# A change to a kernel

A Trainium2 kernel in Tile. Each change is traced through the code before it is run; then its result is given, and at the end why.

## The inputs

From the reference program:

~~~python
D_MODEL = 1024
BATCH = 1
SEQ = 2048
DEPTH = 2
EPS = 1e-6
D_LRU = 384
LRU_HEADS = 6
LRU_HEAD_DIM = D_LRU // LRU_HEADS
CONV_WIDTH = 4
LRU_C = 8.0
MLA_HEADS = 6
QK_NOPE_DIM = 64
QK_ROPE_DIM = 32
V_HEAD_DIM = 64
D_MLA = MLA_HEADS * V_HEAD_DIM
Q_LORA_RANK = 384
KV_LORA_RANK = 256
ROPE_BASE = 10000.0
Q_BLOCK = 128
POOL_WINDOWS = (2, 4, 8, 16)
POOL_GROUP_DIM = 64
D_POOL = POOL_GROUP_DIM * len(POOL_WINDOWS)
D_MIX = D_LRU + D_MLA + D_POOL
IN_SIZES = (D_LRU, D_LRU, Q_LORA_RANK, KV_LORA_RANK, QK_ROPE_DIM, D_MLA, D_POOL, D_POOL)
D_IN = sum(IN_SIZES)
kernel_name = "hybrid_lru_mla_pool_trunk"
_drawn_inputs = setup_inputs
def setup_inputs(seed: int = 0) -> dict:
    key = jax.random.key(seed)
    ks = jax.random.split(key, 20)
    def nrm(k, shape, scale):
        return scale * jax.random.normal(k, shape, jnp.float32)
    u = jax.random.uniform(ks[9], (DEPTH, D_LRU), jnp.float32, minval=0.9, maxval=0.999)
    s = u ** (1.0 / LRU_C)
    lru_lambda = jnp.log(s) - jnp.log1p(-s)
    return {
        "x": nrm(ks[0], (BATCH, SEQ, D_MODEL), 1.0),
        "norm_g": 1.0 + nrm(ks[1], (DEPTH, D_MODEL), 0.02),
        "w_in": nrm(ks[2], (DEPTH, D_MODEL, D_IN), D_MODEL ** -0.5),
        "conv_w": nrm(ks[3], (DEPTH, CONV_WIDTH, D_LRU), CONV_WIDTH ** -0.5),
        "conv_b": nrm(ks[4], (DEPTH, D_LRU), 0.01),
        "w_rg": nrm(ks[5], (DEPTH, LRU_HEADS, LRU_HEAD_DIM, LRU_HEAD_DIM), LRU_HEAD_DIM ** -0.5),
        "b_rg": nrm(ks[6], (DEPTH, D_LRU), 0.01),
        "w_ig": nrm(ks[7], (DEPTH, LRU_HEADS, LRU_HEAD_DIM, LRU_HEAD_DIM), LRU_HEAD_DIM ** -0.5),
        "b_ig": nrm(ks[8], (DEPTH, D_LRU), 0.01),
        "lru_lambda": lru_lambda,
        "q_norm_g": 1.0 + nrm(ks[10], (DEPTH, Q_LORA_RANK), 0.02),
        "w_uq": nrm(ks[11], (DEPTH, Q_LORA_RANK, MLA_HEADS * (QK_NOPE_DIM + QK_ROPE_DIM)), Q_LORA_RANK ** -0.5),
        "kv_norm_g": 1.0 + nrm(ks[12], (DEPTH, KV_LORA_RANK), 0.02),
        "w_ukv": nrm(ks[13], (DEPTH, KV_LORA_RANK, MLA_HEADS * (QK_NOPE_DIM + V_HEAD_DIM)), KV_LORA_RANK ** -0.5),
        "w_pool": nrm(ks[14], (DEPTH, len(POOL_WINDOWS), POOL_GROUP_DIM, POOL_GROUP_DIM), POOL_GROUP_DIM ** -0.5),
        "pool_scale": 1.0 + nrm(ks[15], (DEPTH, D_POOL), 0.1),
        "w_out": nrm(ks[16], (DEPTH, D_MIX, D_MODEL), D_MIX ** -0.5),
        "final_norm_g": 1.0 + nrm(ks[17], (D_MODEL,), 0.02),
    }
def setup_inputs(seed=0):
    import zlib
    import numpy as np
    out = dict(_drawn_inputs(seed))
    spreads = {}
    factors = {'norm_g': 3.911,
     'b_rg': 8.0,
     'b_ig': 8.0,
     'q_norm_g': 8.0,
     'kv_norm_g': 8.0,
     'final_norm_g': 2.876}
    for name, (base, spread) in spreads.items():
        noise = np.random.default_rng([zlib.crc32(name.encode()), seed]).standard_normal(out[name].shape)
        drawn = base * np.exp(spread * noise) if base else spread * noise
        out[name] = __import__('jax').numpy.asarray(drawn.astype(out[name].dtype))
    for name, factor in factors.items():
        out[name] = (out[name] * factor).astype(out[name].dtype)
    return out
~~~

## The kernel

This version passes the check below. Parts that the changes do not touch are left out, as marked.

~~~python
import numpy as np
import concourse.bacc as bacc
import concourse.bass as bass
import concourse.tile as tile
from concourse import mybir
from concourse.bass_utils import run_bass_kernel_spmd
F32 = mybir.dt.float32
F32R = mybir.dt.float32r
F16 = mybir.dt.float16
BF16 = mybir.dt.bfloat16
I32 = mybir.dt.int32
AF = mybir.ActivationFunctionType
ALU = mybir.AluOpType
AX = mybir.AxisListType
PSUM = bass.MemoryType.PSUM
DRAM = bass.MemoryType.DRAM
L = 2
D = 1024
S = 2048
C = 512
NC = S // C
KD = D // 128
EPS = 1e-6
LN64 = float(np.log(64.0))
QK_SCALE = float(96.0 ** -0.5)
NZW = 6
LASTC = ((0, 256), (256, 512))
RATES = (6, 5, 4)
WARM = 34
PT = 4
YG = 3
NL = 15
BANKS = {"mm": 3, "ax": 2, "sm": 1, "po": 1, "su": 1}
PAR = {}
NPAR = 0
# ... lines 36 to 38 left out
RUNITS = [((0, c), (1, c)) for c in range(NC)] + [((2, c), (2, c + 1)) for c in range(0, NC, 2)]
MAGIC = float(0x5F3759DF)
def body(nc, tc, a, ctx):
    pool = lambda name, side, **kw: tc.tile_pool(name=name, bufs=1, side=side, reuse_waits="tile", **kw)
    cst = ctx.enter_context(pool("cst", "left"))
    big = ctx.enter_context(pool("big", "left"))
    zwp = ctx.enter_context(pool("zwp", "left"))
    tp = ctx.enter_context(pool("tp", "left"))
    psum = ctx.enter_context(tc.tile_pool(name="psum", bufs=1, space=PSUM))
    dram = ctx.enter_context(tc.tile_pool(name="dram", bufs=1, space=DRAM))
    zwt = [zwp.tile([128, 3 * 2048], F16, name=f"zw{i}") for i in range(2)]
    def T(name):
        return tp.tile([128, 512], F32, tag="t", bufs=7, name=name)
    def PS(tag, name):
        return psum.tile([128, 512], F32, tag=tag, bufs=BANKS[tag], name=name)
    def dbg(key, shape):
        if key in a:
            return a[key]
        return dram.tile(shape, F32, name=key)
    idh = cst.tile([128, 128], F16, name="idh")
    idb = cst.tile([128, 128], BF16, name="idb")
    mkk = cst.tile([128, 128], BF16, name="mkk")
    mkq = cst.tile([128, 512], BF16, name="mkq")
    ones = cst.tile([128, 128], F32, name="ones")
    on16 = cst.tile([128, 32], F16, name="on16")
    junk = cst.tile([128, 512], BF16, name="junk")
    tiny = cst.tile([128, 2], F32, name="tiny")
    gp = cst.tile([128, L, 3, 4], F32, name="gp")
    par = cst.tile([128, NPAR], F32, name="par")
    gs = cst.tile([128, L, KD], F32, name="gs")
    hsc = cst.tile([128, L, 2], F32, name="hsc")
    hinv = cst.tile([128, L], F32, name="hinv")
    gsq = cst.tile([128, L], F32, name="gsq")
    def view(name, *shape):
        o, n = PAR[name]
        v = par[:, o : o + n]
        if len(shape) == 2:
            return v.rearrange("p (a b) -> p a b", a=shape[0])
        if len(shape) == 3:
            return v.rearrange("p (a b c) -> p a b c", a=shape[0], b=shape[1])
        return v
    ng, prm, kg, qg = view("ng", L, KD), view("prm", L, 3, 8), view("kg", L, 2), view("qg", L, 3)
    pscl, fg, rcnt = view("pscl", L, 2), view("fg", KD), view("rcnt", 2, 17)
    nc.vector.memset(ones[:], 1.0)
    nc.vector.memset(on16[:], 1.0)
    nc.vector.memset(tiny[:, 0:1], 1e-30)
    nc.vector.memset(tiny[:, 1:2], LN64)
    nc.vector.memset(mkq[:], 0.0)
    def masks():
        idf = T("idf")
        nc.sync.dma_start(idf[:, 0:384], a["masks"])
        nc.vector.tensor_copy(idh[:], idf[:, 0:128])
        nc.vector.tensor_copy(idb[:], idf[:, 0:128])
        nc.vector.tensor_copy(mkq[:, 384:512], idf[:, 128:256])
        nc.vector.tensor_copy(mkk[:], idf[:, 256:384])
# ... lines 94 to 102 left out
        nc.scalar.activation(e_, w_, AF.Exp, scale=-1.0)
# ... lines 104 to 119 left out
    def step(item):
        try:
            item[0] = clock[0] + max(1, next(item[1]))
        except StopIteration:
            side.remove(item)
    def spawn(gen):
        item = [clock[0], gen]
        side.append(item)
        step(item)
    def tick():
        clock[0] += 1
        for item in list(side):
            if item[0] <= clock[0]:
                step(item)
    def pow2(ss, out):
        hb = tp.tile([128, 2], I32, tag="p2h", bufs=4, name="hb")
        o = out.bitcast(I32)
        if ss.shape[1] > 1:
            nc.vector.tensor_reduce(out[:, 0:1], ss, AX.X, ALU.add)
            ss = out[:, 0:1]
        nc.vector.tensor_scalar(o[:, 0:1], ss.bitcast(I32), 24, None, ALU.logical_shift_right)
        nc.vector.tensor_scalar(hb[:, 0:1], o[:, 0:1], -1.0, 203.0, ALU.mult, ALU.add)
        nc.vector.tensor_scalar(hb[:, 1:2], o[:, 0:1], 51.0, None, ALU.add)
        nc.vector.tensor_scalar(o, hb[:], 23, None, ALU.logical_shift_left)
    def gains():
        ps = PS("sm", "pp")
        for l in range(L):
            nc.scalar.activation(junk[:, 0:KD], ng[:, l, :], AF.Square, accum_out=gsq[:, l : l + 1])
        nc.tensor.matmul(ps[:, 0:L], ones[:], gsq[:], start=True, stop=True)
        for l in range(L):
            pow2(ps[:, l : l + 1], hsc[:, l, :])
            nc.vector.tensor_scalar(gs[:, l, :], ng[:, l, :], hsc[:, l, 0:1], 2.0 ** -4, ALU.mult, ALU.mult)
            nc.vector.tensor_scalar(hinv[:, l : l + 1], hsc[:, l, 1:2], 2.0 ** 4, None, ALU.mult)
    def small(name, n=2, dt=F32, bufs=4):
        return cst.tile([128, n], dt, tag=name, bufs=bufs, name=name)
    def prep(srcs, gains, outs, sc, tag="sm", done=None):
        raws = []
        ssq = tp.tile([128, 8], F32, tag="ssq", bufs=4, name="ssq")
# ... lines 158 to 164 left out
        for i, (raw, r, kp, n) in enumerate(raws):
            if gains is not None:
                nc.gpsimd.tensor_tensor(r, r, gains[i].unsqueeze(2).broadcast_to([128, kp, n]), ALU.mult)
            nc.scalar.activation(
                junk[:, 0 : kp * n], raw[:, 0 : kp * n], AF.Square, accum_out=ssq[:, i : i + 1]
            )
        yield 1
        ps = PS(tag, "pp")
        n = len(raws)
        nc.tensor.matmul(ps[:, 0:n], ones[:], ssq[:, 0:n], start=True, stop=True)
        pow2(ps[:, 0:n], sc)
        for (raw, r, kp, n), (hi, lo) in zip(raws, outs):
            nc.scalar.activation(hi, r, AF.Copy, scale=sc[:, 0:1])
            nc.vector.scalar_tensor_tensor(lo, r, sc[:, 0:1], hi, ALU.mult, ALU.subtract)
        if done is not None:
            done()
    def rsqrt_compact(psrc, n, post):
        tr = T("tr")
        w = psrc.shape[1]
        nc.vector.transpose(tr[:, 0:w], psrc)
        v = tp.tile([128, w // 32], F32, tag="rv", bufs=3, name="rv")
        y = tp.tile([128, w // 32], F32, tag="ry", bufs=8, name="ry")
        t = tp.tile([128, w // 32], F32, tag="rt", bufs=3, name="rt")
        nc.vector.tensor_scalar(
            v[:], tr[:, 0:w].rearrange("p (b j) -> p b j", j=32)[:, :, 0], 1.0 / n, EPS, ALU.mult, ALU.add
        )
        nc.vector.tensor_scalar(t[:].bitcast(I32), v[:].bitcast(I32), 1, None, ALU.logical_shift_right)
        nc.vector.tensor_scalar(
            y[:].bitcast(I32), t[:].bitcast(I32), -1.0, MAGIC, ALU.mult, ALU.add
        )
        for i in range(3):
            nc.vector.tensor_tensor(t[:], y[:], y[:], ALU.mult)
            nc.vector.scalar_tensor_tensor(t[:], t[:], -0.5, v[:], ALU.mult, ALU.mult)
            nc.vector.scalar_tensor_tensor(y[:], t[:], 1.5, y[:], ALU.add, ALU.mult)
        if post != 1.0:
            nc.vector.tensor_scalar(y[:], y[:], post, None, ALU.mult)
        return y
    def spread(y, rb):
        nc.vector.transpose(
            rb.rearrange("p (b j) -> p b j", j=32), y[:].unsqueeze(2).broadcast_to([128, y.shape[1], 32])
        )
    ydr = [dbg(f"y{l}", [KD, 128, S]) for l in range(L)]
    sgd = [dbg(f"sg{l}", [3, 128, S]) for l in range(L)]
    krd = [dram.tile([NC, 32, 2, C], F16, name=f"kr{l}") for l in range(L)]
    wodr = [dram.tile([KD, 128, 2, KD, 128], F16, name=f"wo{l}") for l in range(L)]
    xdr = [dbg(f"x{l}", [KD, 128, S]) for l in range(L)]
    PASSES = ((0, 0), (0, 1), (1, 0))
    CS = [slice(c * C, (c + 1) * C) for c in range(NC)]
    swap = [(i + 16) % 32 for i in range(32)]
    def layer_start(l, rinv):
        zt = pool("zt", "right")
        st = {"l": l, "zw": {}, "zt": zt, "zp": zt.__enter__(), "x": a["xT"] if l == 0 else xdr[l - 1]}
        hab = [big.tile([128, 2, KD, S // 2], F16, tag=t, name="h" + t) for t in "AB"]
        st["h"] = lambda i, k, c: hab[c // 2][:, i, k, C * (c % 2) : C * (c % 2) + C]
        def LT(name, dt=F32):
            return st["zp"].tile([128, 528], dt, tag="l", bufs=NL, name=name)
        st["LT"] = LT
        def hstage(c, pace, room=None):
# ... lines 223 to 229 left out
            if l == 0:
                na = 1 if c else 2
                accs = [LT("acc")[:, 0:C] for _ in range(na)] if room is None else [room[-1]]
                for k in range(KD):
# ... lines 234 to 238 left out
                    else:
                        sq = LT("sq")[:, 0:C] if c == 0 else T("sq")[:]
                    nc.scalar.activation(sq, xs[k], AF.Square)
                    if k >= na:
                        nc.vector.tensor_tensor(acc, acc, sq, ALU.add)
                    if pace and k == 3 and c and room is None:
                        yield 1
                ps = PS("sm", "pn")
                for n, acc in enumerate(accs):
                    nc.tensor.matmul(ps[:], ones[:], acc, start=n == 0, stop=n == na - 1)
                y = rsqrt_compact(ps[:], D, 1.0)
            else:
                y = rinv[c]
            rb = LT("rb")[:, 0:C]
            spread(y, rb)
            for k in range(KD):
                eng = nc.vector if k % 2 else nc.gpsimd
# ... lines 256 to 263 left out
    ZSETS = ((0, 3, 15, 16, 17), (1, 4, 11, 13), (2, 5, 12, 14), (6, 7), (8, 9, 10))
    ZORDER = tuple(m for z in ZSETS for m in z)
    def zweight(st, m, tag="sm"):
        l = st["l"]
        x = ZORDER.index(m) % NZW
# ... lines 269 to 271 left out
        def done():
            nc.vector.tensor_tensor(sc[:, 2:3], sc[:, 1:2], hinv[:, l : l + 1], ALU.mult)
            nc.vector.tensor_scalar(sc[:, 3:4], sc[:, 2:3], 0.5, None, ALU.mult)
# ... lines 275 to 284 left out
    def zgroup(st, m, c):
        w, sc = st["zw"][m]
        zbank[0] += 1
        ps = PS(("mm", "mm", "po", "mm", "su")[zbank[0] % 5], "zps")
        n = 0
        for k in range(KD):
            for i, j in PASSES:
                nc.tensor.matmul(
                    ps[:], w[:, i, k, :], st["h"](j, k, c), start=n == 0, stop=n == 3 * KD - 1
                )
                n += 1
        return ps, sc
    def layer(st):
        l = st["l"]
        last = l + 1 == L
        LT = st["LT"]
# ... lines 301 to 304 left out
        lsa = mq.tile([128, 11, 528], F32, tag="cqh", name="lsa")
        lsb = mp.tile([128, 7, 528], F32, tag="ckh", name="lsb")
        ssy = cst.tile([128, NC, KD], F32, tag="ssy", bufs=2, name="ssy")
        def emit_y(y, k, c):
            nc.sync.dma_start(ydr[l][k, :, CS[c]], y)
            nc.scalar.activation(junk[:], y, AF.Square, accum_out=ssy[:, c, k : k + 1])
# ... lines 311 to 323 left out
        gws = []
        def lru_weights():
            for j in range(3):
                gr = T("gr")
                g3 = gr[:, 0:256].rearrange("p (g m) -> p g m", g=2)
                nc.sync.dma_start(g3, a["wg"][l, j])
                gw = mq.tile([128, 2, 2, 128], F32R, tag="wq", bufs=3, name="gw")
                nc.scalar.activation(gw[:, 0], g3, AF.Copy)
                nc.vector.tensor_tensor(gw[:, 1], g3, gw[:, 0].bitcast(F32), ALU.subtract)
                gws.append(gw)
        halo = cst.tile([128, 3, 4], F32, tag="halo", bufs=1, name="halo")
        nc.vector.memset(halo[:], 0.0)
        def scratch(c, n):
            x = 6 * (c % 2) + n
            return lsa[:, x, 0:C] if x < 11 else lsb[:, x - 11, 0:C]
        def lru_in(j, c, ps, sc):
            za, xa = lsb[:, 1 + c % 2, :], scratch(c, 0)
            nc.vector.tensor_copy(za[:, 0:3], halo[:, j, 0:3])
            nc.scalar.activation(za[:, 3 : 3 + C], ps[:], AF.Copy, scale=sc[:, 2:3])
            nc.vector.tensor_copy(halo[:, j, 0:3], za[:, C : C + 3])
            nc.scalar.activation(xa, za[:, 0:C], AF.Identity, scale=prm[:, l, j, 0:1], bias=prm[:, l, j, 4:5])
            for t in range(1, 4):
                nc.vector.scalar_tensor_tensor(
                    xa, za[:, t : t + C], prm[:, l, j, t : t + 1], xa, ALU.mult, ALU.add
                )
            xh, xl = LT("xh", F32R), LT("xl", F32R)
            nc.scalar.activation(xh[:, 0:C], xa, AF.Copy)
            nc.vector.tensor_tensor(xl[:, 0:C], xa, xh[:, 0:C].bitcast(F32), ALU.subtract)
            yield YG
            tr, ti, tt, eh = (scratch(c, n) for n in (1, 2, 3, 4))
            for g, t_ in ((0, tr), (1, ti)):
                pg = PS("ax", "pg")
                for n, (i, q) in enumerate(PASSES):
                    nc.tensor.matmul(
                        pg[:], gws[j][:, i, g, :], (xh, xl)[q][:, 0:C], start=n == 0, stop=n == 2
                    )
                nc.scalar.activation(t_, pg[:], AF.Tanh, scale=0.5, bias=gp[:, l, j, g : g + 1])
            nc.scalar.activation(eh, tr, AF.Exp, scale=gp[:, l, j, 2:3], bias=gp[:, l, j, 2:3])
            nc.scalar.activation(tt, tr, AF.Tanh, scale=gp[:, l, j, 3:4], bias=gp[:, l, j, 3:4])
            nc.vector.scalar_tensor_tensor(eh, eh, 1.0, tt, ALU.add, ALU.mult)
            nc.vector.scalar_tensor_tensor(tr, eh, 2.0, eh, ALU.subtract, ALU.mult)
            nc.vector.tensor_scalar(tt, eh, -1.0, 1.0, ALU.mult, ALU.add)
            nc.vector.scalar_tensor_tensor(ti, ti, 1.0, xa, ALU.add, ALU.mult)
            yield 1
            nc.scalar.activation(tr, tr, AF.Sqrt, scale=-1.0, bias=tiny[:, 0:1])
        def lru_out(j, c, ps, sc):
            sg = scratch(c, 5)
            nc.scalar.activation(sg, ps[:], AF.Tanh, scale=sc[:, 3:4])
            nc.vector.scalar_tensor_tensor(sg, sg, 1.0, ps[:], ALU.add, ALU.mult)
            yield YG + 1
            tr, ti, tt, hsn = (scratch(c, n) for n in (1, 2, 3, 4))
            nc.vector.scalar_tensor_tensor(ti, tr, 0.5, ti, ALU.mult, ALU.mult)
            nc.vector.tensor_tensor_scan(hsn, tt, ti, halo[:, j, 3:4], ALU.mult, ALU.add)
            nc.vector.tensor_copy(halo[:, j, 3:4], hsn[:, C - 1 : C])
            nc.vector.scalar_tensor_tensor(sg, sg, sc[:, 3:4], hsn, ALU.mult, ALU.mult)
            emit_y(sg, j, c)
        pws = {}
        H = 15
        def pool_weights(j):
            gr = T("gr")
            nc.sync.dma_start(gr[:, 0:128], a["wp"][l, j])
            pw = LT("pw", F32R)[:, 0:256].rearrange("p (i m) -> p i m", i=2)
            nc.scalar.activation(pw[:, 0], gr[:, 0:128], AF.Copy)
            nc.vector.tensor_tensor(pw[:, 1], gr[:, 0:128], pw[:, 0].bitcast(F32), ALU.subtract)
            prev = tp.tile([128, 16], F32, tag="phalo", bufs=2, name="prev")
            nc.vector.memset(prev[:], 0.0)
            pws[j] = (pw, prev)
        pg_ = {}
        def pool_in(j, c, ps, sc):
# ... lines 393 to 409 left out
            if c == 0:
                nc.vector.tensor_tensor(sb[:, H : H + 16], sb[:, H : H + 16], rcnt[:, j, 0:16], ALU.mult)
            pf = sa[:, 0:C]
            nc.vector.scalar_tensor_tensor(pf, sb[:, H:e], rcnt[:, j, 16:17], zc[:, H:e], ALU.mult, ALU.subtract)
            xh, xl = LT("xh", F32R), LT("xl", F32R)
            nc.scalar.activation(xh[:, 0:C], pf, AF.Copy)
            nc.vector.tensor_tensor(xl[:, 0:C], pf, xh[:, 0:C].bitcast(F32), ALU.subtract)
            yield 3
            pg = PS("ax", "pg")
            for n, (i, q) in enumerate(PASSES):
                nc.tensor.matmul(pg[:], pw[:, i, :], (xh, xl)[q][:, 0:C], start=n == 0, stop=n == 2)
            sg, yf, done = pg_[j, c]
            nc.vector.scalar_tensor_tensor(sg, sg, yf[:, 0:1], pg[:], ALU.mult, ALU.mult)
            emit_y(sg, 6 + j, c)
        def pool_gate(j, c, ps, sc):
            sg = LT("sg")[:, 0:C]
            nc.scalar.activation(sg, ps[:], AF.Tanh, scale=sc[:, 3:4])
            nc.vector.scalar_tensor_tensor(sg, sg, 1.0, ps[:], ALU.add, ALU.mult)
            yf = small("yf", 1, bufs=4)
            nc.vector.tensor_tensor(yf[:], sc[:, 3:4], pscl[:, l, j : j + 1], ALU.mult)
            pg_[j, c] = (sg, yf, None)
            return
            yield
        hats = {}
        lat = {}
        def latent(kind, i, c, ps, sc):
            n = 2 if kind == "k" else 3
            if kind not in hats:
                nm = "ckh" if kind == "k" else "cqh"
                hats[kind] = (mp if kind == "k" else mq).tile([128, 2, n, S], F16, tag=nm, name=nm)
# ... lines 440 to 445 left out
            else:
                sq = LT("sq")[:, 0:C]
                nc.scalar.activation(sq, raw, AF.Square)
                nc.vector.tensor_tensor(lat[kind, c][1], lat[kind, c][1], sq, ALU.add)
            raws, acc = lat[kind, c]
            raws.append(raw)
            if i < n - 1:
                return
            yield 2
            pn = PS("sm", "pn")
            nc.tensor.matmul(pn[:], ones[:], acc, start=True, stop=True)
            y = rsqrt_compact(pn[:], 128 * n, 512.0)
            rb = acc
            spread(y, rb)
            for i, r in enumerate(raws):
                nc.vector.tensor_tensor(r, r, rb, ALU.mult)
                nc.scalar.activation(hat[:, 0, i, CS[c]], r, AF.Copy)
                nc.vector.tensor_tensor(hat[:, 1, i, CS[c]], r, hat[:, 0, i, CS[c]], ALU.subtract)
                yield 1
        wr = mp.tile([128, 2, KD, 32], F16, tag="wr", name="wr")
        krt = mp.tile([128, 2, 512], F16, tag="krt", name="krt")
# ... lines 467 to 493 left out
        wk = mp.tile([128, 2, 2, 384], F16, name="wk")
        wv = mp.tile([128, 2, 2, 384], F16, name="wv")
# ... lines 496 to 516 left out
        def value_weights():
            yield from prep(
                [a["wukv"][l, :, i : i + 1, 384:768] for i in range(2)],
                [kg[:, l, i : i + 1] for i in range(2)],
                [(wv[:, 0, i : i + 1, :], wv[:, 1, i : i + 1, :]) for i in range(2)],
                vsc[:],
            )
            nc.vector.tensor_scalar(gbf[:], gbf[:], 4.0, vsc[:, 1:2], ALU.mult, ALU.mult)
        def query_weights():
            ks = (slice(0, 2), slice(2, 3))
            for _ in range(3):
                wq.append(mq.tile([128, 2, 3, 192], F16, tag="wq", bufs=3, name="wq"))
# ... lines 529 to 537 left out
        def attn_gate(j, c, ps, sc):
            sg = LT("sg")[:, 0:C]
            nc.scalar.activation(sg, ps[:], AF.Tanh, scale=sc[:, 3:4])
            nc.vector.scalar_tensor_tensor(sg, sg, 1.0, ps[:], ALU.add, ALU.mult)
            nc.sync.dma_start(sgd[l][j, :, CS[c]], sg)
            if c == 0:
                nc.vector.tensor_copy(gbf[:, j : j + 1], sc[:, 3:4])
            return
            yield
        kq = []
        def head_tiles(p, where, tag):
            t = where.tile([128, 2, 4, S], F16, tag=tag, name=f"kq{p}")
            kq.append(t)
            nc.gpsimd.memset(t[96:97, :, 0, :], 32768.0)
            for h in range(2):
                for i in range(2):
                    nc.sync.dma_start(
                        t[64:96, h, i, :].rearrange("r (c x) -> r c x", c=NC), krd[l][:, :, i, :].rearrange("c r x -> r c x")
                    )
        def split64(p, i, c, ps, scale):
            t = tp.tile([128, 2, 512], F16, tag="t", bufs=7, name="pq")
            nc.scalar.activation(t[:, 0, :], ps[:], AF.Copy, scale=scale)
            nc.vector.scalar_tensor_tensor(t[:, 1, :], ps[:], scale, t[:, 0, :], ALU.mult, ALU.subtract)
            for h in range(2):
                nc.sync.dma_start(kq[p][0:64, h, i : i + 2, CS[c]], t[64 * h : 64 * h + 64, :, :])
        def keys(p, c, tag):
            ps = PS(tag, "kps")
            for n in range(6):
                k, (i, j) = n // 3, PASSES[n % 3]
                nc.tensor.matmul(
                    ps[:], wk[:, i, k, 128 * p : 128 * p + 128], hats["k"][:, j, k, CS[c]], start=n == 0, stop=n == 5
                )
            split64(p, 0, c, ps, sig[:, 2:3])
        vt = [t[:].rearrange("p (t x) -> p t x", t=8) for t in zwt]
        def values_of(t, tag):
            ps = PS(tag, "vps")
            for n in range(6):
                k, (i, j) = n // 3, PASSES[n % 3]
                nc.tensor.matmul(
                    ps[:, 0:384], hats["k"][:, j, k, 128 * t : 128 * t + 128], wv[:, i, k, :],
                    start=n == 0, stop=n == 5,
                )
            v = vt[t // 8][:, t % 8, :]
            nc.scalar.activation(v[:, 0:384], ps[:, 0:384], AF.Copy, scale=2.0 ** -11)
            nc.vector.scalar_tensor_tensor(
                v[:, 384:768], ps[:, 0:384], 2.0 ** -11, v[:, 0:384], ALU.mult, ALU.subtract
            )
        def query(p, c, tag):
            ps = PS(tag, "qps")
            for n in range(9):
                k, (i, j) = n // 3, PASSES[n % 3]
                nc.tensor.matmul(
                    ps[:], wq[p][:, i, k, 0:128], hats["q"][:, j, k, CS[c]], start=n == 0, stop=n == 8
                )
            split64(p, 2, c, ps, 2.0 ** -13)
        def q_rope(x, tag):
# ... lines 594 to 613 left out
            t = tp.tile([128, 2, 512], F16, tag="t", bufs=7, name="pr")
            nc.scalar.activation(t[:, 0, :], ct[:], AF.Copy)
            nc.vector.tensor_tensor(t[:, 1, :], ct[:], t[:, 0, :], ALU.subtract)
            for g, (p, c, h) in enumerate([(p, c, h) for p, c in units for h in range(2)]):
                nc.sync.dma_start(kq[p][64:96, h, 2:4, CS[c]], t[32 * g : 32 * g + 32, :, :])
        def queries(c, tags, rtag, ps_=(0, 1, 2)):
            for p in ps_:
                query(p, c, tags[p % len(tags)])
                yield 1
            q_rope(c, rtag)
            yield 1
            if c % 2 == 0:
                q_rope(NC + c // 2, rtag)
                yield 1
        def early():
            for t in range(6):
                values_of(t, "ax")
                yield 1
            head_tiles(0, big, "A")
            for c in range(NC):
                keys(0, c, "ax")
                yield 1
            for c in range(2):
                query(0, c, "ax")
                yield 1
        wosc = []
        def out_prep():
            ks = (slice(0, 4), slice(4, 8))
            for n in range(KD):
                sc = small("wosc", 2, bufs=8)
                parts = [tp.tile([128, 2, 4, 128], F16, tag="t", bufs=7, name="wp") for _ in ks]
                yield from prep(
                    [a["wout"][l, n, :, k, :] for k in ks], None, [(w[:, 0], w[:, 1]) for w in parts], sc[:]
                )
                for k, w in zip(ks, parts):
                    nc.sync.dma_start(wodr[l][n][:, :, k, :], w[:])
                wosc.append(sc)
                yield 3
# ... lines 652 to 697 left out
        head_tiles(1, big, "B")
        turn = [0]
        def bank():
            turn[0] += 1
            return ("mm", "po", "mm", "su", "mm")[turn[0] % 5]
        for c in range(NC):
            keys(1, c, bank())
            values_of(6 + c, bank())
        query(1, 0, bank())
        q_rope(0, bank())
        head_tiles(2, kqp, "C")
# ... lines 709 to 712 left out
        def row_max(qc, p, per):
            t = kq[p]
            mx = tp.tile([128, 8, 4], F32, tag="mx", bufs=2, name="mx")
# ... lines 716 to 733 left out
            nm = tp.tile([128, 8], F16, tag="nm", bufs=2, name="nm")
            if qc:
                m8 = tp.tile([128, 8], F32, tag="m8", bufs=2, name="m8")
# ... lines 737 to 752 left out
        def maxima(n, per):
            while maxed[0] < n:
                yield from row_max(*units[maxed[0]], per)
                maxed[0] += 1
# ... lines 757 to 768 left out
        def out_weights():
            for n in range(KD):
                w = ap_[0].tile([128, 2, KD, 128], F16, tag="wo", bufs=8, name="wo")
                nc.sync.dma_start(w[:], wodr[l][n])
                wo[n] = (w, wosc[n])
                yield 2
        ready = {}
        def finish(qc, p, po, su):
# ... lines 777 to 782 left out
            v = tp.tile([128, 16], F32, tag="rv", bufs=3, name="rv")
            w = tp.tile([128, 16], F32, tag="rt", bufs=3, name="rw")
# ... lines 785 to 797 left out
        def scores(qc, p, kb, acc):
# ... lines 799 to 804 left out
            pw_ = pp.tile([128, 2, 512], F32, tag="p32", bufs=3, name="p32")
            ph = pw_[:].bitcast(BF16).rearrange("p h (n e) -> p h n e", e=2)[:, :, :, 1]
            pl = pp.tile([128, 2, 512], F16, tag="pl", bufs=2, name="pl")
# ... lines 808 to 817 left out
            def values():
# ... lines 819 to 837 left out
                if end:
                    spawn(finish(qc, p, po, su))
            return values
        rinv = [None] * NC
        hurry = []
        def outproj(c, rate, tags, yb, keep=None):
            ysc = small("ysc", 2, bufs=2)
            ps = PS("ax", "pp")
            nc.tensor.matmul(ps[:, 0:KD], ones[:], ssy[:, c, :], start=True, stop=True)
            pow2(ps[:, 0:KD], ysc[:])
            for k in range(0, KD, 2):
                yr = [T("yr"), T("yr")]
                for e in range(2):
                    nc.sync.dma_start(yr[e][:], ydr[l][k + e, :, CS[c]])
                yield 1
                for e in range(2):
                    nc.scalar.activation(yb[:, 0, k + e, :], yr[e][:], AF.Copy, scale=ysc[:, 0:1])
                    nc.vector.scalar_tensor_tensor(
                        yb[:, 1, k + e, :], yr[e][:], ysc[:, 0:1], yb[:, 0, k + e, :], ALU.mult, ALU.subtract
                    )
            while c and rinv[c - 1] is None:
                yield 1
            if keep is not None:
                yield from outproj_last(c, rate, yb, ysc, keep)
                return
            acc = tp.tile([128, 512], F32, tag="acc", bufs=1, name="acc")
            q = 0
            for n in range(KD):
                while n not in wo:
                    yield 1
                w, sc = wo[n]
                f = small("of", 1, bufs=4)
                nc.vector.tensor_tensor(f[:], sc[:, 1:2], ysc[:, 1:2], ALU.mult)
                ps = PS("mm" if hurry else tags[n % len(tags)], "ops")
                for m in range(3 * KD):
                    k, (i, j) = m // 3, PASSES[m % 3]
                    nc.tensor.matmul(
                        ps[:], w[:, i, k, :], yb[:, j, k, :], start=m == 0, stop=m == 3 * KD - 1
                    )
                    q += 1
                    if not hurry and q % rate == 0:
                        yield 1
                xr = T("xr")
                nc.sync.dma_start(xr[:], xsrc[n, :, CS[c]])
                nc.vector.scalar_tensor_tensor(xr[:], ps[:], f[:, 0:1], xr[:], ALU.mult, ALU.add)
                nc.sync.dma_start(xdr[l][n, :, CS[c]], xr[:])
                if n == 0:
                    nc.scalar.activation(acc[:], xr[:], AF.Square)
                else:
                    sq = T("sq")
                    nc.scalar.activation(sq[:], xr[:], AF.Square)
                    nc.vector.tensor_tensor(acc[:], acc[:], sq[:], ALU.add)
            yield 1
            ps = PS("ax", "pn")
            nc.tensor.matmul(ps[:], ones[:], acc[:], start=True, stop=True)
            rinv[c] = rsqrt_compact(ps[:], D, 1.0)
        def outproj_last(c, rate, yb, ysc, keep):
            xf, fs = [], small("ol", KD, bufs=1)
            for n in range(KD):
                xf.append(keep())
                nc.sync.dma_start(xf[n][:], xsrc[n, :, CS[c]])
                while n not in wo:
                    yield 1
                nc.vector.tensor_tensor(fs[:, n : n + 1], wo[n][1][:, 1:2], ysc[:, 1:2], ALU.mult)
            q = 0
            for lo, hi in LASTC:
                s, g = slice(lo, hi), slice(c * C + lo, c * C + hi)
                acc = tp.tile([128, 512], F32, tag="acc", bufs=1, name="acc")
                for n in range(KD):
                    ps = PS("mm", "ops")
                    for m in range(3 * KD):
                        k, (i, j) = m // 3, PASSES[m % 3]
                        nc.tensor.matmul(
                            ps[:, s], wo[n][0][:, i, k, :], yb[:, j, k, s],
                            start=m == 0, stop=m == 3 * KD - 1,
                        )
                        q += 1
                        if not hurry and q % rate == 0:
                            yield 1
                    x = xf[n][:, s]
                    nc.vector.scalar_tensor_tensor(x, ps[:, s], fs[:, n : n + 1], x, ALU.mult, ALU.add)
                    if n == 0:
                        nc.scalar.activation(acc[:, s], x, AF.Square)
                    else:
                        sq = T("sq")
                        nc.scalar.activation(sq[:, s], x, AF.Square)
                        if n < KD - 1:
                            nc.vector.tensor_tensor(acc[:, s], acc[:, s], sq[:, s], ALU.add)
                    nc.scalar.activation(x, x, AF.Copy, scale=fg[:, n : n + 1])
                ps = PS("ax", "pn")
                nc.tensor.matmul(ps[:, s], ones[:], acc[:, s], start=True, stop=False)
                nc.tensor.matmul(ps[:, s], ones[:], sq[:, s], start=False, stop=True)
                y = rsqrt_compact(ps[:, s], D, 1.0)
                rb = T("rb")
                spread(y, rb[:, s])
                for n in range(KD):
                    x = xf[n][:, s]
                    nc.vector.tensor_tensor(x, x, rb[:, s], ALU.mult)
                    nc.sync.dma_start(a["out"][n, :, g], x)
        def final(c):
            rb = T("rb")[:]
            spread(rinv[c], rb)
            for k in range(KD):
                xk = T("xk")
                nc.sync.dma_start(xk[:], xdr[l][k, :, CS[c]])
                yield 1 if c == NC - 2 else 3
                nc.vector.scalar_tensor_tensor(xk[:], xk[:], fg[:, k : k + 1], rb, ALU.mult, ALU.mult)
                nc.sync.dma_start(a["out"][k, :, CS[c]], xk[:])
        xsrc = st["x"]
        fp_, kept_ = [], []
        def keep():
            kept_.append(fp_[0].tile([128, 512], F32, tag="x", bufs=8, name="xf"))
            return kept_[-1]
        def out_stream():
            for c in range(NC - 1):
                while ready.get(c, 0) < 3:
                    yield 1
                yb = ap_[0].tile([128, 2, KD, C], F16, tag="yb", bufs=1, name="yb")
                yield from outproj(c, RATES[c], ("sm",), yb)
                if last:
                    yield 1
                    spawn(final(c))
        def later_queries():
            for c in range(2, NC):
                yield from queries(c, ("sm",), "sm")
        while maxed[0] < 3:
            tick()
        lq = later_queries()
# ... lines 966 to 991 left out
        yb3 = big.tile([128, 2, KD, C], F16, tag="B", name="yb3")
# ... lines 993 to 1009 left out
            def starts():
                yield 2
                yield from nst["hstage"](0, True)
                yield from nst["hstage"](1, True)
            def weights(ms):
                for m in ms:
                    yield from zweight(nst, m, "ax")
# ... lines 1017 to 1047 left out
def arrange(x, norm_g, w_in, conv_w, conv_b, w_rg, b_rg, w_ig, b_ig, lru_lambda,
            q_norm_g, w_uq, kv_norm_g, w_ukv, w_pool, pool_scale, w_out, final_norm_g):
    f = np.float32
    A = lambda v: np.ascontiguousarray(np.asarray(v))
# ... lines 1052 to 1058 left out
    par["ng"] = A(np.asarray(norm_g).reshape(L, KD, 128).transpose(2, 0, 1))
    prm = np.zeros((128, L, 3, 8), f)
    per = lambda v: np.asarray(v).reshape(L, 3, 128).transpose(2, 0, 1)
    for t in range(4):
        prm[:, :, :, t] = per(np.asarray(conv_w)[:, t])
    for i, v in enumerate((conv_b, b_rg, b_ig, lru_lambda)):
        prm[:, :, :, 4 + i] = per(v)
    par["prm"] = prm
    wg = np.zeros((L, 3, 128, 2, 128), f)
    for g, w in enumerate((np.asarray(w_rg), np.asarray(w_ig))):
        for h in range(6):
            r = 64 * (h % 2)
            wg[:, h // 2, r : r + 64, g, r : r + 64] = w[:, h]
    ins["wg"] = wg
    wp = np.zeros((L, 2, 128, 128), f)
    for g in range(4):
        r = 64 * (g % 2)
        wp[:, g // 2, r : r + 64, r : r + 64] = np.asarray(w_pool)[:, g]
    ins["wp"] = wp
    par["pscl"] = A(np.asarray(pool_scale).reshape(L, 2, 128).transpose(2, 0, 1))
    par["kg"] = A(np.asarray(kv_norm_g).reshape(L, 2, 128).transpose(2, 0, 1))
    par["qg"] = A(np.asarray(q_norm_g).reshape(L, 3, 128).transpose(2, 0, 1))
    par["fg"] = A(np.asarray(final_norm_g).reshape(KD, 128).T)
    uq = np.asarray(w_uq).reshape(L, 3, 128, 3, 2, 96).transpose(0, 3, 2, 1, 4, 5)
    ins["wuq"] = A(
        np.concatenate(
# ... lines 1085 to 1099 left out
    two = lambda t, c: np.tile(t[:, C * c : C * c + C], (2, 1))
# ... lines 1101 to 1114 left out
def launch(nc, ins, outs):
    from contextlib import ExitStack
    a = {}
    for k, v in ins.items():
        a[k] = nc.dram_tensor(k, v.shape, F32, kind="ExternalInput").ap()
    for k, s in outs.items():
        a[k] = nc.dram_tensor(k, s, F32, kind="ExternalOutput").ap()
    with tile.TileContext(nc) as tc, ExitStack() as ctx:
        body(nc, tc, a, ctx)
    if not nc.is_finalized():
        nc.finalize()
def kernel(**arrays):
    ins = arrange(**arrays)
    nc = bacc.Bacc("TRN2", target_bir_lowering=False, num_devices=1)
    launch(nc, ins, {"out": [KD, 128, S]})
    r = run_bass_kernel_spmd(nc, [ins], core_ids=[0])
    out = r.results[0]["out"]
    return np.ascontiguousarray(out.reshape(D, S).T)[None]
~~~

## The check

Each version is built for the chip and then run in the instruction-level simulator with its race detector on. The run must end, and the outputs must be finite and agree with the reference within bounds. A version can fail by a data race, a semaphore race, a deadlock, NaN or inf, wrong values, a read of memory that it has not written, or a refusal by the build. The simulator fills memory that was never written with NaN and refuses most reads of bytes that still belong to an earlier tile. Tile gives a tile its slot at its first write; tiles of one tag take their slots in the order in which the code first writes them, while other ready work may be reordered; a deadlock over slots is found when the kernel is built. The race detector takes semaphore waits and drains, with what follows from them, as order. Queue order serves between TensorE's matmuls and transposes, except in the row-tile case below; on another engine it does not order a compute instruction's write after an earlier compute instruction's read, whatever the distance. It also counts as data races, when nothing orders them, two engines on one PSUM bank and 32-partition quadrant, reads included; two matmuls from different row tiles of one tiling mode into one bank and quadrant; and two Pool instructions in which different Q7 cores both read or both write the same 16 partitions, the cores being counted from each operand's start partition. A wait on an engine's compute instruction covers its earlier compute instructions. Most reads of SBUF or PSUM bytes last written under another tensor's name are refused, padding included.

## Change 1, to the kernel above

~~~diff
--- before.py
+++ after.py
@@ -47,8 +47,8 @@
     psum = ctx.enter_context(tc.tile_pool(name="psum", bufs=1, space=PSUM))
     dram = ctx.enter_context(tc.tile_pool(name="dram", bufs=1, space=DRAM))
     zwt = [zwp.tile([128, 3 * 2048], F16, name=f"zw{i}") for i in range(2)]
-    def T(name):
-        return tp.tile([128, 512], F32, tag="t", bufs=7, name=name)
+    def T(name, dt=F32):
+        return tp.tile([128, 512], dt, tag="t", bufs=7, name=name)
     def PS(tag, name):
         return psum.tile([128, 512], F32, tag=tag, bufs=BANKS[tag], name=name)
     def dbg(key, shape):
@@ -59,7 +59,8 @@
     idb = cst.tile([128, 128], BF16, name="idb")
     mkk = cst.tile([128, 128], BF16, name="mkk")
     mkq = cst.tile([128, 512], BF16, name="mkq")
-    ones = cst.tile([128, 128], F32, name="ones")
+    on22 = cst.tile([128, 128], F32R, name="on22")
+    ones = on22[:].bitcast(F32)
     on16 = cst.tile([128, 32], F16, name="on16")
     junk = cst.tile([128, 512], BF16, name="junk")
     tiny = cst.tile([128, 2], F32, name="tiny")
@@ -79,7 +80,7 @@
         return v
     ng, prm, kg, qg = view("ng", L, KD), view("prm", L, 3, 8), view("kg", L, 2), view("qg", L, 3)
     pscl, fg, rcnt = view("pscl", L, 2), view("fg", KD), view("rcnt", 2, 17)
-    nc.vector.memset(ones[:], 1.0)
+    nc.vector.memset(on22[:], 1.0)
     nc.vector.memset(on16[:], 1.0)
     nc.vector.memset(tiny[:, 0:1], 1e-30)
     nc.vector.memset(tiny[:, 1:2], LN64)
@@ -145,7 +146,7 @@
         ps = PS("sm", "pp")
         for l in range(L):
             nc.scalar.activation(junk[:, 0:KD], ng[:, l, :], AF.Square, accum_out=gsq[:, l : l + 1])
-        nc.tensor.matmul(ps[:, 0:L], ones[:], gsq[:], start=True, stop=True)
+        nc.tensor.matmul(ps[:, 0:L], ones, gsq[:], start=True, stop=True)
         for l in range(L):
             pow2(ps[:, l : l + 1], hsc[:, l, :])
             nc.vector.tensor_scalar(gs[:, l, :], ng[:, l, :], hsc[:, l, 0:1], 2.0 ** -4, ALU.mult, ALU.mult)
@@ -171,13 +172,20 @@
         yield 1
         ps = PS(tag, "pp")
         n = len(raws)
-        nc.tensor.matmul(ps[:, 0:n], ones[:], ssq[:, 0:n], start=True, stop=True)
+        nc.tensor.matmul(ps[:, 0:n], ones, ssq[:, 0:n], start=True, stop=True)
         pow2(ps[:, 0:n], sc)
         for (raw, r, kp, n), (hi, lo) in zip(raws, outs):
             nc.scalar.activation(hi, r, AF.Copy, scale=sc[:, 0:1])
             nc.vector.scalar_tensor_tensor(lo, r, sc[:, 0:1], hi, ALU.mult, ALU.subtract)
         if done is not None:
             done()
+    def halve(acc, hi, lo):
+        nc.scalar.activation(hi, acc, AF.Copy)
+        nc.vector.tensor_tensor(lo, acc, hi.bitcast(F32), ALU.subtract)
+        return hi, lo
+    def colsum(ps, parts):
+        for n, x in enumerate(parts):
+            nc.tensor.matmul(ps, on22[:], x, start=n == 0, stop=n == 1)
     def rsqrt_compact(psrc, n, post):
         tr = T("tr")
         w = psrc.shape[1]
@@ -245,7 +253,7 @@
                         yield 1
                 ps = PS("sm", "pn")
                 for n, acc in enumerate(accs):
-                    nc.tensor.matmul(ps[:], ones[:], acc, start=n == 0, stop=n == na - 1)
+                    nc.tensor.matmul(ps[:], ones, acc, start=n == 0, stop=n == na - 1)
                 y = rsqrt_compact(ps[:], D, 1.0)
             else:
                 y = rinv[c]
@@ -331,6 +339,19 @@
                 nc.scalar.activation(gw[:, 0], g3, AF.Copy)
                 nc.vector.tensor_tensor(gw[:, 1], g3, gw[:, 0].bitcast(F32), ALU.subtract)
                 gws.append(gw)
+        def parted(x):
+            xs = LT("xa", F32R)[:, 0:C], LT("xb", F32R)[:, 0:C]
+            for t, h, o in ((xs[0], slice(0, 64), slice(64, 128)), (xs[1], slice(64, 128), slice(0, 64))):
+                nc.scalar.activation(t[h], x[h], AF.Copy)
+                nc.vector.tensor_tensor(t[o], x[h], t[h].bitcast(F32), ALU.subtract)
+            return xs
+        def blocks(ps, w, xs):
+            for i in range(2):
+                for b in range(2):
+                    h = slice(64 * b, 64 * b + 64)
+                    nc.tensor.matmul(
+                        ps[h, :], w[i][:, h], xs[b], start=i == 0, stop=i == 1, tile_position=(0, 64 * b)
+                    )
         halo = cst.tile([128, 3, 4], F32, tag="halo", bufs=1, name="halo")
         nc.vector.memset(halo[:], 0.0)
         def scratch(c, n):
@@ -346,17 +367,12 @@
                 nc.vector.scalar_tensor_tensor(
                     xa, za[:, t : t + C], prm[:, l, j, t : t + 1], xa, ALU.mult, ALU.add
                 )
-            xh, xl = LT("xh", F32R), LT("xl", F32R)
-            nc.scalar.activation(xh[:, 0:C], xa, AF.Copy)
-            nc.vector.tensor_tensor(xl[:, 0:C], xa, xh[:, 0:C].bitcast(F32), ALU.subtract)
+            xs = parted(xa)
             yield YG
             tr, ti, tt, eh = (scratch(c, n) for n in (1, 2, 3, 4))
             for g, t_ in ((0, tr), (1, ti)):
                 pg = PS("ax", "pg")
-                for n, (i, q) in enumerate(PASSES):
-                    nc.tensor.matmul(
-                        pg[:], gws[j][:, i, g, :], (xh, xl)[q][:, 0:C], start=n == 0, stop=n == 2
-                    )
+                blocks(pg, [gws[j][:, i, g, :] for i in range(2)], xs)
                 nc.scalar.activation(t_, pg[:], AF.Tanh, scale=0.5, bias=gp[:, l, j, g : g + 1])
             nc.scalar.activation(eh, tr, AF.Exp, scale=gp[:, l, j, 2:3], bias=gp[:, l, j, 2:3])
             nc.scalar.activation(tt, tr, AF.Tanh, scale=gp[:, l, j, 3:4], bias=gp[:, l, j, 3:4])
@@ -411,13 +427,10 @@
                 nc.vector.tensor_tensor(sb[:, H : H + 16], sb[:, H : H + 16], rcnt[:, j, 0:16], ALU.mult)
             pf = sa[:, 0:C]
             nc.vector.scalar_tensor_tensor(pf, sb[:, H:e], rcnt[:, j, 16:17], zc[:, H:e], ALU.mult, ALU.subtract)
-            xh, xl = LT("xh", F32R), LT("xl", F32R)
-            nc.scalar.activation(xh[:, 0:C], pf, AF.Copy)
-            nc.vector.tensor_tensor(xl[:, 0:C], pf, xh[:, 0:C].bitcast(F32), ALU.subtract)
+            xs = parted(pf)
             yield 3
             pg = PS("ax", "pg")
-            for n, (i, q) in enumerate(PASSES):
-                nc.tensor.matmul(pg[:], pw[:, i, :], (xh, xl)[q][:, 0:C], start=n == 0, stop=n == 2)
+            blocks(pg, [pw[:, i, :] for i in range(2)], xs)
             sg, yf, done = pg_[j, c]
             nc.vector.scalar_tensor_tensor(sg, sg, yf[:, 0:1], pg[:], ALU.mult, ALU.mult)
             emit_y(sg, 6 + j, c)
@@ -451,9 +464,10 @@
             raws.append(raw)
             if i < n - 1:
                 return
+            parts = halve(acc, LT("sqh", F32R)[:, 0:C], LT("sql", F32R)[:, 0:C])
             yield 2
             pn = PS("sm", "pn")
-            nc.tensor.matmul(pn[:], ones[:], acc, start=True, stop=True)
+            colsum(pn[:], parts)
             y = rsqrt_compact(pn[:], 128 * n, 512.0)
             rb = acc
             spread(y, rb)
@@ -699,7 +713,7 @@
         turn = [0]
         def bank():
             turn[0] += 1
-            return ("mm", "po", "mm", "su", "mm")[turn[0] % 5]
+            return ("mm", "po", "mm", "su", "sm")[turn[0] % 5]
         for c in range(NC):
             keys(1, c, bank())
             values_of(6 + c, bank())
@@ -843,7 +857,7 @@
         def outproj(c, rate, tags, yb, keep=None):
             ysc = small("ysc", 2, bufs=2)
             ps = PS("ax", "pp")
-            nc.tensor.matmul(ps[:, 0:KD], ones[:], ssy[:, c, :], start=True, stop=True)
+            nc.tensor.matmul(ps[:, 0:KD], ones, ssy[:, c, :], start=True, stop=True)
             pow2(ps[:, 0:KD], ysc[:])
             for k in range(0, KD, 2):
                 yr = [T("yr"), T("yr")]
@@ -887,15 +901,15 @@
                     sq = T("sq")
                     nc.scalar.activation(sq[:], xr[:], AF.Square)
                     nc.vector.tensor_tensor(acc[:], acc[:], sq[:], ALU.add)
+            parts = halve(acc[:], T("sqh", F32R)[:], T("sql", F32R)[:])
             yield 1
             ps = PS("ax", "pn")
-            nc.tensor.matmul(ps[:], ones[:], acc[:], start=True, stop=True)
+            colsum(ps[:], parts)
             rinv[c] = rsqrt_compact(ps[:], D, 1.0)
         def outproj_last(c, rate, yb, ysc, keep):
-            xf, fs = [], small("ol", KD, bufs=1)
+            xf, fs = keep(), small("ol", KD, bufs=1)
             for n in range(KD):
-                xf.append(keep())
-                nc.sync.dma_start(xf[n][:], xsrc[n, :, CS[c]])
+                nc.sync.dma_start(xf[:, n, :], xsrc[n, :, CS[c]])
                 while n not in wo:
                     yield 1
                 nc.vector.tensor_tensor(fs[:, n : n + 1], wo[n][1][:, 1:2], ysc[:, 1:2], ALU.mult)
@@ -914,7 +928,7 @@
                         q += 1
                         if not hurry and q % rate == 0:
                             yield 1
-                    x = xf[n][:, s]
+                    x = xf[:, n, s]
                     nc.vector.scalar_tensor_tensor(x, ps[:, s], fs[:, n : n + 1], x, ALU.mult, ALU.add)
                     if n == 0:
                         nc.scalar.activation(acc[:, s], x, AF.Square)
@@ -925,15 +939,17 @@
                             nc.vector.tensor_tensor(acc[:, s], acc[:, s], sq[:, s], ALU.add)
                     nc.scalar.activation(x, x, AF.Copy, scale=fg[:, n : n + 1])
                 ps = PS("ax", "pn")
-                nc.tensor.matmul(ps[:, s], ones[:], acc[:, s], start=True, stop=False)
-                nc.tensor.matmul(ps[:, s], ones[:], sq[:, s], start=False, stop=True)
+                nc.tensor.matmul(ps[:, s], ones, acc[:, s], start=True, stop=False)
+                nc.tensor.matmul(ps[:, s], ones, sq[:, s], start=False, stop=True)
                 y = rsqrt_compact(ps[:, s], D, 1.0)
                 rb = T("rb")
                 spread(y, rb[:, s])
-                for n in range(KD):
-                    x = xf[n][:, s]
-                    nc.vector.tensor_tensor(x, x, rb[:, s], ALU.mult)
-                    nc.sync.dma_start(a["out"][n, :, g], x)
+                for n in range(0, KD, 2):
+                    x = xf[:, n : n + 2, s]
+                    nc.vector.tensor_tensor(
+                        x, x, rb[:, s].unsqueeze(1).broadcast_to([128, 2, hi - lo]), ALU.mult
+                    )
+                    nc.sync.dma_start(a["out"][n : n + 2, :, g].rearrange("n p s -> p n s"), x)
         def final(c):
             rb = T("rb")[:]
             spread(rinv[c], rb)
@@ -944,10 +960,9 @@
                 nc.vector.scalar_tensor_tensor(xk[:], xk[:], fg[:, k : k + 1], rb, ALU.mult, ALU.mult)
                 nc.sync.dma_start(a["out"][k, :, CS[c]], xk[:])
         xsrc = st["x"]
-        fp_, kept_ = [], []
+        fp_ = []
         def keep():
-            kept_.append(fp_[0].tile([128, 512], F32, tag="x", bufs=8, name="xf"))
-            return kept_[-1]
+            return fp_[0].tile([128, KD, C], F32, tag="x", bufs=1, name="xf")
         def out_stream():
             for c in range(NC - 1):
                 while ready.get(c, 0) < 3:
@@ -959,7 +974,7 @@
                     spawn(final(c))
         def later_queries():
             for c in range(2, NC):
-                yield from queries(c, ("sm",), "sm")
+                yield from queries(c, ("sm", "mm"), "sm")
         while maxed[0] < 3:
             tick()
         lq = later_queries()
@@ -1068,12 +1083,12 @@
     for g, w in enumerate((np.asarray(w_rg), np.asarray(w_ig))):
         for h in range(6):
             r = 64 * (h % 2)
-            wg[:, h // 2, r : r + 64, g, r : r + 64] = w[:, h]
+            wg[:, h // 2, 0:64, g, r : r + 64] = wg[:, h // 2, 64:128, g, r : r + 64] = w[:, h]
     ins["wg"] = wg
     wp = np.zeros((L, 2, 128, 128), f)
     for g in range(4):
         r = 64 * (g % 2)
-        wp[:, g // 2, r : r + 64, r : r + 64] = np.asarray(w_pool)[:, g]
+        wp[:, g // 2, 0:64, r : r + 64] = wp[:, g // 2, 64:128, r : r + 64] = np.asarray(w_pool)[:, g]
     ins["wp"] = wp
     par["pscl"] = A(np.asarray(pool_scale).reshape(L, 2, 128).transpose(2, 0, 1))
     par["kg"] = A(np.asarray(kv_norm_g).reshape(L, 2, 128).transpose(2, 0, 1))
~~~

### Trace

1. Hunks in diff order.
- `T` takes a dtype; tag "t", 7 slots, 2 KiB each as before.
- `ones` becomes a float32 view of the F32R tile `on22`, whose memset now goes through `on22[:]`; the users of `ones[:]` become `ones`.
- New helpers `halve` (ACT copy, DVE subtract) and `colsum` (two F32R matmuls into one bank).
- New `parted` and `blocks`: tag "l" tiles `xa` and `xb`, and column-tiled F32R matmuls into an "ax" bank.
- `lru_in` and `pool_in` use them in place of `xh`, `xl` and three passes.
- `latent` and `outproj` take two extra tiles (tag "l", tag "t") and call `colsum`.
- `bank()` gives "sm" at index 4. `later_queries` alternates "sm" and "mm".
- `outproj_last` holds one `[128, KD, C]` tile, with paired multiplies and stores.
- `arrange` fills both row halves of `wg` and `wp`.

2. `on22`. `nc.vector.memset(on22[:], 1.0)` writes all 128 x 128 words, and 1.0 is exact in any reduced mantissa. `ones = on22[:].bitcast(F32)` is the same tensor, so its name and its bytes are those that were written. Every printed use reads after this memset, which comes ahead of `gains`. Is an F32R memset legal? The Trainium skill does not say; the dtype is 4 bytes wide, and ACT and DVE already write F32R tiles in `gw`. The printed lines show no objection.

3. `arrange`. Head h=0: r=0, and `wg[:, 0, 0:64, g, 0:64]` and `wg[:, 0, 64:128, g, 0:64]` both receive `w[:, 0]`, shape (2,64,64). h=1: r=64, columns 64:128 on both row halves. h=5: pair 2, r=64. All integer indices are basic, so target and source shapes agree. `wp` does the same with g=0..3, `g // 2` in 0..1. The old zero off-diagonal blocks are gone, so any remaining full 128x128 product with these weights would be wrong. The printed users of `gws` and `pws` are exactly the two that the diff converts.

4. `parted`, arithmetic. `xs[0]`: ACT writes partitions 0:64 with the rounded x[0:64]; DVE writes partitions 64:128 with x[0:64] minus that. `xs[1]`: ACT writes 64:128 from x[64:128]; DVE writes 0:64 with the remainder. All 128 partitions of both are written over columns 0:512, and the matmuls read just `[:, 0:C]`. `blocks` with b=0: weight columns 0:64 hold the even head's matrix in both row halves, so the K=128 contraction gives W_e^T(hi + lo) of x[0:64], on output partitions 0:64. b=1: columns 64:128, the odd head, xs[1], output 64:128. i=0 and i=1 add the weight's high and low parts. The result holds the three former products and the low-low one besides. Values agree.

5. `parted`, engine rules. DVE's inputs are `x[h]` and `t[h].bitcast(F32)`, both SBUF, both starting at 0 or both at 64: same quadrant, so neither is the hang's instruction A. The output starts in the other half. The Trainium skill's hold rule for VectorE judges inputs and output start quadrants separately, so a differing output start costs a hold only. Starts 0 and 64 with 64 partitions stay inside the memory. The DVE read of `t[h]` after ACT's write is a tile dependency that Tile orders.

6. `blocks`, PSUM. Issue order: (i=0,b=0) start, (0,1) start, (1,0), (1,1). Does the second start clear the first's bits? By the Trainium skill's PSUM page, a zero region is the bank times the written quadrants: b=0 covers quadrants 0 and 1, b=1 covers 2 and 3. The groups are independent. Both tiles have row position 0, so they are not different row tiles, and different column tiles may share a bank on disjoint partitions. The ACT or DVE reader of `pg[:]` comes after all four through Tile's dependencies.

7. `blocks`, operand legality. Stationary `w[i][:, h]` is [128,64], moving is [128,512], output is [64,512] fp32 in one bank; both operands F32R. Position `(0, 64 * b)` matches where the operands start: SBUF at 0, PSUM at 0 or 64. One doubt stays: the PSUM page remarks that float32r matmuls force col_grp=0xf, which sits badly with a column tile at 64. That remark concerns which quadrants get cleared, and it says that these followed the quadrants written. No printed rule refuses an F32R column tile. This is open to the builder and is the largest doubt.

8. `halve` and `colsum`. n=0: start, not stop; n=1: stop, with `stop=n == 1` matching two parts. hi + lo restores acc to well over 20 bits, so the norms agree. In `latent`, acc is complete once `i < n - 1` fails; halve reads it, and `spread(y, rb)` with `rb = acc` overwrites it later, a WAR that Tile orders. `sqh` and `sql` are both fully written before `colsum`.

9. Tag "l" pressure, 15 slots. Two extra tiles live across `yield 2`. For the q set (8, 9, 10), one chunk holds 3 raws, acc and 2 parts; a following chunk adds raws, acc and a `sq`, about 11 in all, plus two `pw` if they are still held. `xa` and `xb` replace `xh` and `xl` one for one. Parts of `latent`, `pool_in` and the driver loop are left out, so an exact total is not formed; the estimate fits within 15.

10. Tag "t", 7 slots. `sqh` and `sql` live across one `yield 1`, then `rsqrt_compact` takes `tr`. Beside them `final(c-1)` can hold `rb` and one `xk`: four. `yr` pairs belong to a later or earlier stretch of the same stream, or to the last outproj: six. `finish` is partly left out; its printed tiles are "rv" and "rt". There is no cycle in the lines shown.

11. `bank()`. Turns: keys c=0 1 "po", values 2 "mm", then "su", "sm", "mm", "po", "mm", "su"; query turn 9 "sm"; q_rope turn 10 "mm", as before. "sm" has one slot; each `keys`, `values_of` and `query` writes and evacuates within one call with no yield. `prep` and `latent` also allocate "sm" after their yields and read it straight away. No holder crosses a yield here. For `later_queries`, p=1 uses "mm" the same way, and q_rope keeps "sm". The "mm" holders in `scores` are left out.

12. `outproj_last`. `xf = keep()` is 8 x 512 x 4 = 16 KiB, equal to the eight former tiles. The loads fill `xf[:, n, :]` for n=0..7. In the tail n=0,2,4,6: x is [128,2,256], `rb[:, s].unsqueeze(1)` broadcasts to the same shape, and both inputs start at partition 0. In-place elements coincide. The store's destination `[2,128,256]` rearranged to p n s matches, and the last n=6 covers 6:8. Every output row is written once per half. `fg` scaling precedes, and `rb[:, s]` is written by `spread`.

13. Weighing. No certain fault emerged. The riskiest new access is the column-tiled F32R pair into one bank; `h = slice(64 * b, 64 * b + 64)` closes its order and its zero regions by keeping the groups in separate quadrants. What remains is a possible build refusal over F32R with a column position, and less likely a slot cycle in the hidden loop. The forecast is that the version passes, a build refusal being the likeliest alternative.

Verdict before the run: it passes the check (chance of passing: 66 in 100).

### Result

The version was refused by the build.

~~~text
AssertionError: memset: ap has dtype dt.float32r, which MEMSET cannot write (the compiler back end fails NEFF generation with NCC_IXCG864, an ISA check); memset a float32 bitcast of the access pattern instead, ap.bitcast(dt.float32), which fills it with the constant's float32 bits (a float32r matmul truncates the low 12 mantissa bits of whatever the tile holds)
  line 1144, in kernel: launch(nc, ins, {"out": [KD, 128, S]})
  line 1138, in launch: body(nc, tc, a, ctx)
  line 83, in body: nc.vector.memset(on22[:], 1.0)
~~~

## Trying a fix

The message says that a memset cannot write an access pattern of dtype float32r, and it points at line 83, `nc.vector.memset(on22[:], 1.0)`. The change made `on22` an F32R tile with `cst.tile([128, 128], F32R, name="on22")` and moved the memset of the former float32 `ones` to `on22[:]`. That line hands the F32R dtype to the memset. Step 2 raised this question and passed it on the word width and on other instructions' F32R writes, which does not carry over to a memset. The repair can fill the same 128 x 128 words through a float32 view. `ones`, bound above as `on22[:].bitcast(F32)`, is that view. `on22` stays F32R for `colsum`. The other printed memsets write F32, F16 or BF16 tiles and need no repair.

~~~diff
--- before.py
+++ after.py
@@ -81,5 +81,5 @@
     ng, prm, kg, qg = view("ng", L, KD), view("prm", L, 3, 8), view("kg", L, 2), view("qg", L, 3)
     pscl, fg, rcnt = view("pscl", L, 2), view("fg", KD), view("rcnt", 2, 17)
-    nc.vector.memset(on22[:], 1.0)
+    nc.vector.memset(ones, 1.0)
     nc.vector.memset(on16[:], 1.0)
     nc.vector.memset(tiny[:, 0:1], 1e-30)
~~~

The memset now sees float32 and writes the bits of 1.0 into the same tensor. Its low 12 mantissa bits are zero, so the float32r truncation loses nothing. The patch adds no tile and no byte. The refusal came early in `body`, so later faults may still show: a refusal of the F32R column tiles in `blocks`, or a slot deadlock over tags "l" or "t". These lower the chance, but a pass is likelier. Chance of passing: 66 in 100.

The patched version was refused by the build.

~~~text
DOES NOT COMPILE: (Matmult: I-617)Source Kernel "kernel:"File "kernel.py",line 352 [INTERNAL_ERROR] [NCC_IXCG864] ISA check failed
 6# 0x000055D6D85A259B in bin/walrus_driver
[cut]
~~~

### A second try, on top of the first

The first fault is gone: the build passes the memset, and another fault that it hid now shows, at code generation. The message, cut at its end, fails the ISA check on matmul I-617 at line 352. Counted from the diff's hunk start at 339, that is `nc.tensor.matmul` in `blocks`, an F32R product with 64 stationary columns at `tile_position=(0, 64 * b)`. The PSUM page of the Trainium skill says that float32r matmuls force col_grp=0xf, all four column groups. A tile of two groups very likely contradicts that; step 7 left this open. The message does not tell b=0 from b=1. The repair needs full-width products, here with block-diagonal `wg` and `wp`, and a high and a low part of all of x. Only the column tiles are withdrawn; `halve`, `colsum`, the banks and the wide `xf` stay.

~~~diff
--- before.py
+++ after.py
@@ -341,16 +341,8 @@
                 gws.append(gw)
         def parted(x):
-            xs = LT("xa", F32R)[:, 0:C], LT("xb", F32R)[:, 0:C]
-            for t, h, o in ((xs[0], slice(0, 64), slice(64, 128)), (xs[1], slice(64, 128), slice(0, 64))):
-                nc.scalar.activation(t[h], x[h], AF.Copy)
-                nc.vector.tensor_tensor(t[o], x[h], t[h].bitcast(F32), ALU.subtract)
-            return xs
+            return halve(x, LT("xa", F32R)[:, 0:C], LT("xb", F32R)[:, 0:C])
         def blocks(ps, w, xs):
-            for i in range(2):
-                for b in range(2):
-                    h = slice(64 * b, 64 * b + 64)
-                    nc.tensor.matmul(
-                        ps[h, :], w[i][:, h], xs[b], start=i == 0, stop=i == 1, tile_position=(0, 64 * b)
-                    )
+            for n, (i, q) in enumerate(PASSES):
+                nc.tensor.matmul(ps[:], w[i], xs[q], start=n == 0, stop=n == 2)
         halo = cst.tile([128, 3, 4], F32, tag="halo", bufs=1, name="halo")
         nc.vector.memset(halo[:], 0.0)
@@ -1084,10 +1076,10 @@
         for h in range(6):
             r = 64 * (h % 2)
-            wg[:, h // 2, 0:64, g, r : r + 64] = wg[:, h // 2, 64:128, g, r : r + 64] = w[:, h]
+            wg[:, h // 2, r : r + 64, g, r : r + 64] = w[:, h]
     ins["wg"] = wg
     wp = np.zeros((L, 2, 128, 128), f)
     for g in range(4):
         r = 64 * (g % 2)
-        wp[:, g // 2, 0:64, r : r + 64] = wp[:, g // 2, 64:128, r : r + 64] = np.asarray(w_pool)[:, g]
+        wp[:, g // 2, r : r + 64, r : r + 64] = np.asarray(w_pool)[:, g]
     ins["wp"] = wp
     par["pscl"] = A(np.asarray(pool_scale).reshape(L, 2, 128).transpose(2, 0, 1))
~~~

The F32R products in `blocks` are again 128 columns wide and start at position 0, three per bank, as in the passing kernel, with the same block-diagonal weights and the same two tag "l" tiles. `colsum` has that full-width form too. The build placed every slot before code generation refused, so a slot deadlock is unlikely. What remains is a race or a wrong value in the paired multiplies and stores, which looks small. Chance of passing: 87 in 100.

The patched version passed the check.

The run shows a build, matching values and no race in the simulator; the patched version was not run on a chip. The patch cures both refusals but gives up the 64-column tiles. "Only the column tiles are withdrawn" is too narrow: the split of each half into its own tile, the doubled rows of `wg` and `wp` and the low-low product went too. The two hunks of the second try were tested together, on top of the first patch. "The repair needs full-width products" is stronger than the runs show.

## Why change 1 failed

Two rules decide, both at the build. A MEMSET may not have a float32r output; the builder's message is the source, and the dtype is refused, not the value or the shape. Before the change `ones` was an `F32` tile, so its memset met no such rule.

The compiler back end also refuses a product in `blocks`, where F32R meets 64 stationary columns and a column `tile_position`. Why is an inference from the forced column groups; the runs show that full-width F32R products build. The earlier lines took the whole 128 columns without a tile position, in three `PASSES` over block-diagonal weights, and that protected them.

On a chip. The build refuses this version, so no program exists and nothing reaches a chip.

The trace in hindsight. Step 2 met the first deciding line and closed it wrongly. It asked "Is an F32R memset legal?" and answered with "the dtype is 4 bytes wide, and ACT and DVE already write F32R tiles in `gw`". The writers of `gw` are `nc.scalar.activation(gw[:, 0], ...)` and `nc.vector.tensor_tensor(gw[:, 1], ...)`; neither is a memset, so they say nothing of what MEMSET may write. Each printed memset of the kernel before the change goes to a tile declared `F32`, `F16` or `BF16`, and each printed F32R tile (`gw`, `pw`, `xh`, `xl`) is written by `activation` or `tensor_tensor`. That made the new line the only one of its kind, and the doubt belonged in the verdict. Step 13 leaves the memset out of "What remains", and its forecast of a pass is wrong.

Step 7 had the second fault in hand. It quoted the forced col_grp=0xf beside a column tile at 64, then set it aside as a remark on clearing. Step 13 rightly named a build refusal there as the likeliest failure, yet 66 in 100 gave that doubt too little weight: the kernel's printed F32R matmuls all had 128 stationary columns and no tile position.

Steps 9 and 10 forecast no slot deadlock, and the patched version has none; their counts of 11 and six are still unproven, since they rest on left-out lines.

To carry over. When a change gives a tile the dtype float32r, check every instruction that touches it by its own kind and shape: `activation` or `tensor_tensor` writing float32r does not show that a memset may, and full-width float32r matmuls do not show that column-tiled ones may. The build refused both here.
